# A change to a kernel

A Trainium2 kernel in raw Bass. Each change is traced through the code before it is run; then its result is given, and at the end why.

## The inputs

From the reference program:

~~~python
D_MODEL = 1024
BATCH = 1
SEQ = 256
DEPTH = 2
CHUNK = 64
Q_BLOCK = 128
HEAD_DIM = 64
EPS = 1e-6
NEG_INF = -1e30
A_HEADS = 8
A_KV_HEADS = 2
A_GROUP = A_HEADS // A_KV_HEADS
A_WINDOW = 128
A_WIN_CHUNKS = A_WINDOW // CHUNK
B_HEADS = 8
IDX_HEADS = 8
IDX_DIM = 32
TOPK_MAX = 256
C_HEADS = 8
C_Q_LORA = 384
C_KV_LORA = 256
C_NOPE = 64
C_ROPE = 32
C_V = 64
ROPE_BASE = 10000.0
NUM_BUCKETS = 32
MAX_DISTANCE = 128
N_BRANCH = 3
BRANCH_W = A_HEADS * HEAD_DIM
XA_HEADS = 4
XA_HEAD_DIM = D_MODEL // XA_HEADS
N_MEM = 256
D_FF = 3584
N_EXPERTS = 8
TOP_K_EXPERTS = 2
IN_SPLITS = (A_HEADS * HEAD_DIM, A_KV_HEADS * HEAD_DIM, A_KV_HEADS * HEAD_DIM,
             B_HEADS * HEAD_DIM, HEAD_DIM, HEAD_DIM,
             IDX_HEADS * IDX_DIM, IDX_DIM, IDX_HEADS,
             C_Q_LORA, C_KV_LORA, C_ROPE,
             N_BRANCH * D_MODEL)
IN_COLS = sum(IN_SPLITS)
kernel_name = "chunk_causal_hybrid_gated_mixers_moe"
~~~

The reference program's inputs, by name, type and shape:

~~~text
x: float32 [1, 256, 1024]
mem: float32 [1, 256, 1024]
rel_bias: float32 [32, 16]
norm_mix: float32 [2, 1024]
w_in: float32 [2, 1024, 5448]
sinks: float32 [2, 8]
mla_q_norm: float32 [2, 384]
mla_kv_norm: float32 [2, 256]
mla_w_uq: float32 [2, 384, 768]
mla_w_ukv: float32 [2, 256, 1024]
w_branch: float32 [2, 3, 512, 1024]
w_out: float32 [2, 1024, 1024]
norm_xa: float32 [2, 1024]
norm_mem: float32 [2, 1024]
xa_wq: float32 [2, 1024, 1024]
xa_wkv: float32 [2, 1024, 2048]
xa_wo: float32 [2, 1024, 1024]
norm_ffn: float32 [2, 1024]
ffn_w_gu: float32 [1, 1024, 7168]
ffn_w_down: float32 [1, 3584, 1024]
moe_w_router: float32 [1, 1024, 8]
moe_b_router: float32 [1, 8]
moe_w_gu: float32 [1, 8, 1024, 7168]
moe_w_down: float32 [1, 8, 3584, 1024]
final_norm: float32 [1024]
~~~

## The kernel

This version passes the check below. Parts that the changes do not touch are left out, as marked.

~~~python
from contextlib import ExitStack, contextmanager
import numpy as np
import concourse.bass as bass
from concourse import mybir
F32 = mybir.dt.float32
F32R = mybir.dt.float32r
I32 = mybir.dt.int32
ALU = mybir.AluOpType
ACT = mybir.ActivationFunctionType
AX = mybir.AxisListType
P = 128
S = 256
NT = S // P
D = 1024
# ... lines 15 to 26 left out
F = 3584
E = 8
# ... lines 29 to 35 left out
RAW = 2048
PIECE_SLOTS = 4
PIECE = 1024
UNITS = F // 512 * 6
# ... lines 40 to 45 stand in the diff
    c[:, C_IOTA:C_IOTA + P] = np.arange(P)[None, :]
    c[:, C_TRI:C_TRI + P] = np.arange(P)[:, None] < np.arange(P)[None, :]
    c[:, C_ONES:C_ONES + P] = 1.0
    inv = np.float32(10000.0) ** (-np.arange(0, C_ROPE, 2, dtype=np.float32) / np.float32(C_ROPE))
    ang = np.arange(S, dtype=np.float32)[:, None] * inv[None, :].astype(np.float32)
    for t in range(NT):
# ... lines 52 to 57 stand in the diff
    nf = np.maximum(n, 1).astype(np.float32)
    scaled = np.log(nf / np.float32(exact)) / np.float32(np.log(128 / exact)) * np.float32(half - exact)
    large = np.minimum(exact + scaled.astype(np.int32), half - 1)
    bucket = np.where(rel > 0, half, 0) + np.where(n < exact, n, large)
    onehot = (np.arange(BUCKETS)[:, None] == bucket[None, :]).astype(np.float32)
    return c, onehot
class Tally:
    def __init__(self, nc, ctx, known):
        self.nc, self.ctx, self.known = nc, ctx, known
        self.total, self.steps, self.per_trip = {}, {}, {}
# ... lines 68 to 73 left out
        self.total[s] = 0
        self.names[s] = name
        return s
    def mark(self, sem, *step, by=1):
        self.total[sem] += by
        self.last = (self.names[sem], self.total[sem], self.loop)
        if step:
            self.steps[step] = self.last
        return by
    def same(self, *step):
        self.steps[step] = self.last
# ... lines 85 to 87 left out
    def at(self, *step):
        if self.known is None:
            return 1
        name, value, loop = self.known[0][step]
        if loop is None or loop != self.loop:
            return value
        return (self.pair if name in self.by_pair else self.i) * self.known[1][(loop, name)] + value
    @contextmanager
    def perhaps(self):
        after = dict(self.total)
        yield
        self.total = after
    def previous(self, *step):
        if self.known is None:
            return 1
        name, value, loop = self.known[0][step]
        per_trip = self.known[1][(loop, name)]
        return self.i * per_trip + (value - per_trip)
    def final(self, *step):
        if self.known is None:
            return 1
        name, value, loop = self.known[0][step]
        return value + (self.known[2][loop] - 1) * self.known[1][(loop, name)]
    @contextmanager
    def trips(self, eng, loop, n):
        before = dict(self.total)
# ... lines 114 to 118 left out
        for sem in self.total:
# ... lines 120 to 124 left out
    def pairs(self, eng, loop, n):
        before = dict(self.total)
# ... lines 127 to 132 left out
        for sem in self.total:
# ... lines 134 to 137 left out
class Columns:
    def __init__(self, name, source, rows, col, width, number, unit0, piece0):
        self.name, self.width, self.number = name, width, number
# ... lines 141 to 144 left out
        self.units, self.pieces = [], []
        for k0 in range(0, kt, per_unit):
            ku = min(per_unit, kt - k0)
# ... lines 148 to 154 left out
    blocks, units, pieces, order = {}, [], [], []
    segments = []
    number = 0
    def product(l, name, source, rows, col, cols, step=512):
# ... lines 159 to 193 left out
BLOCKS = [(c, min(WIDE, F - c)) for c in range(0, F, WIDE)]
def mixer_stream(gu, down):
    out = []
    def columns(name, col, width, first):
        ku = RAW // width
        for k in range(0, KD, ku):
            out.append((name, gu, P * k, ku, first + col, width))
    def down_units(col, width):
        for row in range(col, col + width, 256):
            out.append(("D", down, row, 2, 0, D))
    for j, (col, width) in enumerate(BLOCKS):
# ... lines 205 to 210 left out
def trunk(nc, a, out, consts, onehot, known):
    with ExitStack() as ctx:
        tally = Tally(nc, ctx, known)
        mark, same, now, at, previous, final = tally.mark, tally.same, tally.now, tally.at, tally.previous, tally.final
        blocks, units, pieces, order, segments = plan(a)
        room = [nc.sbuf_base if not callable(nc.sbuf_base) else nc.sbuf_base()]
        room[0] = (room[0] + 31) // 32 * 32
        def place(name, shape, dt=F32, offset=None):
            size = int(np.prod(shape[1:])) * 4
            if offset is None:
                offset = room[0]
                room[0] += (size + 31) // 32 * 32
            return nc.alloc_sbuf_tensor_at(name, shape, dt, offset=offset)
# ... lines 224 to 227 left out
        region = room[0]
# ... lines 229 to 232 left out
        biasA_at = room[0]
        biasA = place("biasA", [P, A_H, S])
        biasB = place("biasB", [P, B_H, S])
        cst = place("cst", [P, N_CONST])
# ... lines 237 to 243 left out
        K1 = 1024
# ... lines 245 to 305 left out
        tab = place("tab", [P, 2, E + 2, 4], offset=region + 27 * K1)
        cur = place("cur", [P, 2, 4], offset=region + 27 * K1 + 512)
        gate_back = place("gate_back", [P, 2], offset=region + 27 * K1 + 576)
        rt = place("rt", [P, 12, NT, E], offset=region + 28 * K1)
        r_raw = place("r_raw", [P, KD, E], offset=region + 29 * K1)
        r_hi = place("r_hi", [P, KD, E], F32R, offset=region + 29 * K1 + 256)
        r_lo = place("r_lo", [P, KD, E], F32R, offset=region + 29 * K1 + 512)
# ... lines 313 to 318 stand in the diff
        raw_loaded = [sem(f"raw{i}_loaded") for i in range(RAW_SLOTS)]
        gain_loaded = [sem(f"gain{i}_loaded") for i in range(2)]
        bank_full = [sem(f"bank{b}_full") for b in range(8)]
        act_freed = [sem(f"bank{b}_freed_by_act") for b in range(8)]
        dve_freed = [sem(f"bank{b}_freed_by_dve") for b in range(8)]
        freed = (act_freed, dve_freed)
        bias_stored = sem("bias_stored")
        bias_loaded = sem("bias_loaded")
        choice_ready = sem("choice_ready")
# ... lines 328 to 333 stand in the diff
        tally.by_pair.update(("gather_full", "gather_high", "gather_low", "xg_moved", "xg_moved_low"))
        half_ready = sem("half_ready")
# ... lines 336 to 350 left out
        piece_used = sem("piece_used")
# ... lines 352 to 364 left out
        vector_step = sem("vector_step")
        y_high = sem("y_high")
        x_loaded = [sem(f"x{q}_loaded") for q in range(2)]
        ident_loaded = sem("ident_loaded")
        first_gain_loaded = sem("first_gain_loaded")
        xg_moved = sem("xg_moved")
# ... lines 371 to 376 stand in the diff
            return ap.rearrange("p (h k) -> p h k", h=n)
        def load_unit(sp, n, src, size, l_base=None, m=None):
            slot = n % RAW_SLOTS
            if n >= RAW_SLOTS:
                if m is None:
                    sp.wait_ge(low_ready, last_piece[n - RAW_SLOTS] + 1)
                else:
                    sp.wait_ge(low_ready, now(low_ready, l_base + 2 * (m - RAW_SLOTS) + 2))
            sp.dma_start(raw[:, slot, 0:size].rearrange("p (k n) -> p k n", k=src.shape[1]), src).then_inc(
                raw_loaded[slot], mark(raw_loaded[slot], "raw", n, by=16))
        last_piece = {}
        for blk in order:
            for p_, (u, *_) in enumerate(blk.pieces):
                last_piece[u] = blk.piece0 + p_
        for u0, p0, trips in segments:
            for m in range(UNITS * trips):
                last_piece[u0 + m] = p0 + 2 * m + 1
        class Splitter:
            def __init__(self, eng, high):
                self.eng, self.high, self.next = eng, high, 0
            def one(self, p, unit, off, size):
                slot, ps = unit % RAW_SLOTS, p % PIECE_SLOTS
                src = raw[:, slot, off:off + size]
                if self.high:
                    if off == 0:
                        self.eng.wait_ge(raw_loaded[slot], at("raw", unit))
                    if p >= PIECE_SLOTS:
                        self.eng.wait_ge(piece_used, now(piece_used, p - PIECE_SLOTS + 1))
                    self.eng.activation(whi[:, ps, 0:size], src, ACT.Copy).then_inc(high_ready, mark(high_ready, "high", p))
# ... lines 406 to 490 left out
        def fill(pe, b, reader):
            if tally.total[b, "act"]:
                pe.wait_ge(act_freed[b], now(act_freed[b], tally.total[b, "act"]))
            if tally.total[b, "dve"]:
                pe.wait_ge(dve_freed[b], now(dve_freed[b], tally.total[b, "dve"]))
            tally.total[b, reader] += 1
        MIXERS = {
# ... lines 498 to 505 left out
        def dense_pe(pe, turn_rest, turn_next):
# ... lines 507 to 538 left out
            def columns(p, b0, i, half=None):
                piece(p, [(hT_hi[:, 2 * i + c, t * P:(t + 1) * P], hT_lo[:, 2 * i + c, t * P:(t + 1) * P], c, b0 + t,
                               i == 0 and c == 0, i == 3 and c == 1) for c in range(2) for t in range(NT)],
                      half)
# ... lines 543 to 584 left out
            def pieces(p, n):
                for q in range(p, p + n):
                    sp_.one(q, U0 + (q - P0) // 2, PIECE * ((q - P0) % 2), PIECE)
# ... lines 588 to 611 left out
            def pieces(p, n):
                for q in range(p, p + n):
                    sp_.one(q, U0 + (q - P0) // 2, PIECE * ((q - P0) % 2), PIECE)
# ... lines 615 to 653 left out
        def gather_pe(pe, g, which):
# ... lines 655 to 657 left out
            for n_ in (0, 2):
                if which == "next":
                    for b in GATHER[n_:n_ + 2]:
                        j = 3 if b in (0, 2) else 2
                        if b < 2:
                            pe.wait_ge(act_freed[b], at(g, "silu", j, b))
                        else:
                            pe.wait_ge(dve_freed[b], at(g, "act", j, b - 2))
                for q in range(2):
                    b = GATHER[n_ + q]
                    for low in range(2):
                        for t in range(NT):
                            if low:
                                pe.wait_ge(norm_ready, at("h_lo", t))
                            for i in range(2):
                                k = 2 * (n_ + q) + i
                                src = h_lo[:, t] if low else h_hi[t]
# ... lines 675 to 694 stand in the diff
            l, u0, p0, trips, rnd = MIXERS[g]
            for b in GATHER:
                if tally.total[b, "act"]:
# ... lines 698 to 705 stand in the diff
                          stop=True).then_inc(bank_full[4 + nb], mark(bank_full[4 + nb], g, "empty", nb))
            gather_pe(pe, g, "first")
            keep_busy(pe, 6, 12)
            with tally.pairs(pe, g, trips) as (expert, second):
                q = [0]
                def piece(acts, parts, ends):
                    p = p0 + q[0]
                    q[0] += 1
                    pe.wait_ge(high_ready, at("high", p))
# ... lines 715 to 720 left out
                    for c, (k, b, first, last) in enumerate(parts):
                        wl = wlo[:, p % PIECE_SLOTS, 512 * c:512 * c + 512]
                        ins = pe.matmul(bank[b][:, :], hi[:, k, 0:P], wl, start=False, stop=last)
                        if ends and last and c == 0:
                            ins.then_inc(bank_full[4], mark(bank_full[4], g, "out0"))
                    ins.then_inc(piece_used, mark(piece_used, "used", p))
                def columns(name, j, first=0, last=None):
                    b0 = 0 if name == "G" else 2
                    width = BLOCKS[j][1]
                    if first == 0:
                        for c in range(width // 512):
                            fill(pe, b0 + c, "act" if name == "G" else "dve")
                    per = PIECE // width
                    for i in list(range(KD // per))[first:last]:
                        if name == "G" and j == 0 and i % 2 == 0:
                            pe.wait_ge(gather_low, tally.pair * 4 + at(g, "gathered", "first", max(i // 2, 1)))
                        if per == 1:
                            parts = [(i, b0 + c, i == 0, i == KD - 1) for c in range(2)]
                        else:
                            parts = [(per * i + c, b0, per * i + c == 0, per * i + c == KD - 1) for c in range(per)]
                        piece((xg_hi, xg_lo), parts, False)
                    same(g, name, j)
                def down(j, first=0, last=None):
# ... lines 744 to 751 stand in the diff
                        k = parts[0][2] + i
                        ends = j == len(BLOCKS) - 1 and i == n - 1
# ... lines 754 to 762 left out
                for j in range(N):
                    columns("G", j)
                    if j:
# ... lines 766 to 779 stand in the diff
                        with pe.If(second > 0):
                            gather_pe(pe, g, "next")
# ... lines 782 to 785 left out
                same(g, "out1")
                with pe.If(second < 1):
                    pe.wait_ge(xg_moved, at(g, "moved", 0))
# ... lines 789 to 798 stand in the diff
                for n_, b in enumerate(GATHER):
                    act.wait_ge(gather_full, at(g, "gather", which, n_))
                    act.activation(xg_hi[:, 2 * n_:2 * n_ + 2], heads(bank[b][:, :], 2),
                                   ACT.Copy).then_inc(gather_high, mark(gather_high, "hi", g, "gather", which, n_))
            def move_second():
# ... lines 804 to 814 stand in the diff
            with tally.pairs(act, g, trips) as (expert, second):
                q = [0]
                def pieces(n):
                    for _ in range(n):
                        sp_.one(p0 + q[0], u0 + q[0] // 2, PIECE * (q[0] % 2), PIECE)
                        q[0] += 1
                def high_hidden(j):
                    for c, (b, col, k) in enumerate(hid_parts(j)):
                        act.wait_ge(bank_full[b], at(g, "hid", j, c))
                        act.activation(hidTw_hi[:, k:k + 4], heads(bank[b][:, :], 4), ACT.Copy).then_inc(
                            high_copied, mark(high_copied, "hi", g, "hid", j, c))
                def silu(j):
                    act.wait_ge(piece_used, at(g, "G", j))
                    for c in range(BLOCKS[j][1] // 512):
# ... lines 829 to 839 stand in the diff
                pieces(2)
                for j in (1, 2):
# ... lines 842 to 851 left out
                with act.If(second > 0):
                    high_gathered("next")
# ... lines 854 to 860 stand in the diff
                if which == "next":
                    dve.tensor_copy(gate_back[:, :], cur[:, 0, 2:4]).then_inc(expert_step, mark(expert_step, g, "gate back", which))
                    dve.wait_ge(expert_step, at(g, "gate back", which))
                dve.tensor_copy(cur[:, :, :], row).then_inc(expert_step, mark(expert_step, g, "cur", which))
            def find_places(which, t, q):
                if which == "next":
                    dve.wait_ge(expert_step, at(g, "cur", which))
                place_of = cur[:, q, t:t + 1] if which == "next" else tab[:, rnd, q, t:t + 1]
                dve.tensor_scalar(pick[:, t, q * P:(q + 1) * P], cst[:, C_IOTA:C_IOTA + P], place_of, None,
                                  ALU.is_equal).then_inc(expert_step, mark(expert_step, g, "pick", which))
            def low_gathered(which):
                for n_, b in enumerate(GATHER):
# ... lines 873 to 891 stand in the diff
                for q in range(2):
                    find_places("first", t, q)
            meanwhile()
            find_row("first", tab[:, rnd, 0:2, :])
            low_gathered("first")
            with tally.pairs(dve, g, trips) as (e, second):
                q = [0]
                def pieces(n):
                    for _ in range(n):
                        sp_.one(p0 + q[0], u0 + q[0] // 2, PIECE * (q[0] % 2), PIECE)
                        q[0] += 1
                def low_hidden(j):
                    for c, (b, col, k) in enumerate(hid_parts(j)):
                        dve.wait_ge(high_copied, at("hi", g, "hid", j, c))
                        dve.tensor_tensor(hidTw_lo[:, k:k + 4], heads(bank[b][:, :], 4), hidTw_hi[:, k:k + 4].bitcast(F32),
                                          ALU.subtract).then_inc(dve_freed[b], mark(dve_freed[b], "lo", g, "hid", j, c))
                def act_times_up(j):
                    dve.wait_ge(piece_used, at(g, "U", j))
                    for c in range(BLOCKS[j][1] // 512):
                        cs = slice(512 * c, 512 * c + 512)
# ... lines 912 to 924 stand in the diff
                find_row("next", tab[:, rnd, bass.ds(e + 1, 2), :])
                for t in range(NT):
# ... lines 927 to 947 left out
                    low_gathered("next")
                with dve.If(second < 1):
# ... lines 950 to 958 stand in the diff
        def route(dve):
            dve.wait_ge(bank_full[7], at("logits_turned"))
            dve.wait_ge(router_loaded, at("r_b"))
            for t in range(NT):
                dve.scalar_tensor_tensor(rt[:, 0, t], bank[7][:, t * E:(t + 1) * E], rstd(1, "ffn", t), r_bias[:, :],
                                         ALU.mult, ALU.add).then_inc(*((dve_freed[7], mark(dve_freed[7], "logits")) if t else
                                                                       (vector_step, mark(vector_step))))
            dve.wait_ge(dve_freed[7], at("logits"))
            def step(ins):
                ins.then_inc(vector_step, mark(vector_step))
                dve.wait_ge(vector_step, tally.total[vector_step])
            for t in range(NT):
                dve.max(rt[:, 8, t], rt[:, 0, t]).then_inc(vector_step, mark(vector_step))
            dve.wait_ge(vector_step, tally.total[vector_step])
            dve.tensor_scalar(rs[:, 4:6].unsqueeze(2), rt[:, 8, :, 0:1], -1.0, None, ALU.mult).then_inc(
                top_ready, mark(top_ready, "top"))
            step(dve.memset(rt[:, 8, :, 2:8], -TAKEN))
            for t in range(NT):
                dve.match_replace(rt[:, 1, t], rt[:, 8, t], rt[:, 0, t], TAKEN).then_inc(vector_step, mark(vector_step))
            dve.wait_ge(vector_step, tally.total[vector_step])
            dve.tensor_scalar(rt[:, 5], rt[:, 1], 0.5 * TAKEN, None, ALU.is_lt).then_inc(choice_ready, mark(choice_ready, "chosen"))
            dve.wait_ge(choice_ready, at("chosen"))
# ... lines 981 to 984 left out
            step(dve.reciprocal(rs[:, 8:10], rs[:, 6:8]))
            gates_of = rs[:, 8:10].unsqueeze(2).to_broadcast([P, NT, E])
            for rnd in range(2):
                dve.tensor_tensor(tab[:, rnd, 0:E, 2:4].rearrange("p e t -> p t e"), rt[:, 7], gates_of, ALU.mult).then_inc(
                    vector_step, mark(vector_step))
# ... lines 990 to 997 stand in the diff
                                     ALU.subtract).then_inc(norm_ready, mark(norm_ready, "h_lo", t))
        def route_again(dve):
# ... lines 1000 to 1007 stand in the diff
            sp.dma_start(gain_row[:, :], a["norm_mix"][0:1, :]).then_inc(
                first_gain_loaded, mark(first_gain_loaded, 0, "mix", "gain row", by=16))
            n = 0
            def straight(l):
                nonlocal n
                while units[n] is not None:
                    src, k0, ku, col, width = units[n]
                    view = src.rearrange("(k p) n -> p k n", p=P)[:, k0:k0 + ku, col:col + width]
                    load_unit(sp, n, view, ku * width)
                    n += 1
                    if n == 1:
                        sp.wait_ge(x_loaded[0], at("x_in", 0))
                        sp.dma_start(cst[:, C_IDENT + P:], consts[:, C_IDENT + P:]).then_inc(
                            consts_loaded, mark(consts_loaded, "consts", by=16))
            def dense_gu(j, n, base=None, m0=0, halves=(0, 1, 0, 1), sides=(0, 0, 1, 1)):
                view = a["ffn_w_gu"].rearrange("e (k p) n -> p (e k) n", p=P)
                for m in range(4):
                    src = view[:, 4 * halves[m]:4 * halves[m] + 4, bass.ds(512 * j + F * sides[m], 512)]
                    load_unit(sp, n + m, src, RAW, base, None if base is None else m0 + m)
            def dense_down(k, n, base=None, m0=0):
                view = a["ffn_w_down"].rearrange("e (k p) n -> p (e k) n", p=P)
                for m in range(2):
                    load_unit(sp, n + m, view[:, bass.ds(k + 2 * m, 2), :], RAW, base, None if base is None else m0 + m)
            def expert_trip(g, expert):
# ... lines 1032 to 1038 stand in the diff
            with tally.trips(sp, "dense", J - 1) as i:
                dense_gu(i + 1, U0 + 4, P0 + 8, 0)
                dense_down(4 * i, U0 + 8, P0 + 8, 4)
            for c in range(2):
                load_unit(sp, U0 + UNITS - 2 + c, a["ffn_w_down"].rearrange("e (k p) n -> p (e k) n", p=P)
# ... lines 1044 to 1048 left out
            def store_out(g):
                for t in range(NT):
                    sp.wait_ge(y_normed, at(g, "fin", "y", t))
                    sp.dma_start(out.rearrange("b (t p) d -> p (b t) d", p=P)[:, t:t + 1, :], y_out[:, t:t + 1, :]).then_inc(
                        out_stored, mark(out_stored, g, "out_stored", t, by=16))
            sp.wait_ge(more_known, at("more"))
# ... lines 1055 to 1065 left out
        def _(pool):
# ... lines 1067 to 1129 left out
            for l in range(DEPTH):
# ... lines 1131 to 1154 left out
                if l:
                    pool.wait_ge(bank_full[7], at(l, "X", "S", 1, 7))
                    pool.dma_start(r_raw[:, :, :], a["moe_w_router"][0].rearrange("(k p) e -> p k e", p=P)).then_inc(
                        router_loaded, mark(router_loaded, "r_w", by=16))
                    pool.dma_start(r_bias[:, :], a["moe_b_router"][0].partition_broadcast(P)).then_inc(
                        router_loaded, mark(router_loaded, "r_b", by=16))
                for t in range(NT):
                    normalise(l, "X", t, X_H, smX[:, t])
# ... lines 1163 to 1178 stand in the diff
        def _(act):
            sp_ = Splitter(act, True)
            def square(key, src, dst, col):
                act.activation(dst, src, ACT.Square, accum_out=stats[:, col:col + 1]).then_inc(
# ... lines 1183 to 1193 left out
            def transposed_high(key, hi, kt0, t, b, kts=4):
                act.wait_ge(bank_full[b], at(*key))
                act.activation(hi[:, kt0:kt0 + kts, t * P:(t + 1) * P], heads(bank[b][:, 0:kts * P], kts), ACT.Copy).then_inc(
# ... lines 1197 to 1270 left out
            for l in range(DEPTH):
# ... lines 1272 to 1439 left out
                if l:
                    def high_of_h(t):
                        act.activation(h_hi[t][:, :], h[:, t, :], ACT.Copy, scale=rstd(l, "ffn", t)).then_inc(
# ... lines 1443 to 1446 left out
                    act.activation(logits_T[:, :], bank[0][0:E, 0:S], ACT.Copy).then_inc(
# ... lines 1448 to 1450 left out
                    for t in range(NT):
                        act.activation(rt[:, 6, t], rt[:, 0, t], ACT.Exp, bias=rs[:, 4 + t:5 + t]).then_inc(
                            exp_ready, mark(exp_ready, "rexp", t))
                    act.activation(stats[:, 94:95], stats[:, 95:96], ACT.Silu).then_inc(exp_ready, mark(exp_ready, "silu's table"))
                    mixer_act(act, sp_, "experts")
                else:
                    dense_act(act, sp_)
                sp_.next = segments[l][1] + PIECES * segments[l][2]
# ... lines 1459 to 1466 stand in the diff
            act.wait_ge(more_known, at("more"))
            again = act.value_load(more[0:1, 0:1], min_val=0, max_val=1)
            final_squares("experts")
# ... lines 1470 to 1846 left out
        def _(dve):
            sp_ = Splitter(dve, False)
            def norm_ms(l, name):
                c0, n = cols(l, name)
                key = (l, name)
# ... lines 1852 to 1863 left out
            def norm(l, name, src, dst, g):
                norm_ms(l, name)
                key = (l, name)
# ... lines 1867 to 1896 left out
            def scaled_scores(l, m, t, heads_of, buf, bias, scale):
                nk = NK[t]
                j0 = S - nk
                for b, hs in heads_of:
                    dve.wait_ge(bank_full[b], at(l, m, "S", t, b))
                    step = hs[1] - hs[0]
# ... lines 1903 to 1907 left out
                    src = heads(bank[b][:, 0:n * nk], n)
                    if bias is None:
                        ins = dve.tensor_scalar(dst, src, scale, None, ALU.mult)
                    else:
                        bv = bias[:, :, j0:S].rearrange("p (g two) k -> p two g k", two=2)[:, hs[0] % 2, hs[0] // 2:hs[0] // 2 + n]
                        ins = dve.scalar_tensor_tensor(dst, src, scale, bv, ALU.mult, ALU.add)
# ... lines 1914 to 1981 left out
            def add_to_x(l, name, b, t):
# ... lines 1983 to 1985 left out
                if name == "WO":
                    ins = dve.scalar_tensor_tensor(x[:, t, cs], bank[bk][:, 0:512], 0.5, x[:, t, cs], ALU.mult, ALU.add)
                else:
                    ins = dve.tensor_tensor(x[:, t, cs], bank[bk][:, 0:512], x[:, t, cs], ALU.add)
                ins.then_inc(dve_freed[bk], mark(dve_freed[bk], "merge", l, name, b, t))
            def index_scores(l, t):
                nk = NK[t]
                sc = score[:, t, 0:nk]
                for n_, hh in enumerate([r + 4 * g for r in range(4) for g in range(2)]):
# ... lines 1995 to 1997 left out
                    src = bank[4 + r][:, g * nk:(g + 1) * nk]
# ... lines 1999 to 2001 left out
                    else:
                        ins = dve.scalar_tensor_tensor(sc, src, w_, sc, ALU.mult, ALU.add)
# ... lines 2004 to 2306 left out
def build(fresh, shapes):
    known = None
    for _ in range(2):
        nc = fresh()
        a = {n: nc.dram_tensor(f"in_{n}", shapes[n], F32, kind="ExternalInput").ap() for n in _INS}
        consts = nc.dram_tensor("in_consts", [P, N_CONST], F32, kind="ExternalInput").ap()
        onehot = nc.dram_tensor("in_onehot", [BUCKETS, 384], F32, kind="ExternalInput").ap()
        out = nc.dram_tensor("out", [1, S, D], F32, kind="ExternalOutput").ap()
        tally = trunk(nc, a, out, consts, onehot, known)
# ... lines 2316 to 2325 left out
~~~

## The check

Each version is built for the chip and then run in the instruction-level simulator with its race detector on. The run must end, and the outputs must be finite and agree with the reference within bounds. A version can fail by a data race, a semaphore race, a deadlock, NaN or inf, wrong values, a read of memory that it has not written, or a refusal by the build. The simulator fills memory that was never written with NaN and refuses most reads of bytes that still belong to an earlier tile. The race detector takes semaphore waits and drains, with what follows from them, as order. Queue order serves between TensorE's matmuls and transposes, except in the row-tile case below; on another engine it does not order a compute instruction's write after an earlier compute instruction's read, whatever the distance. It also counts as data races, when nothing orders them, two engines on one PSUM bank and 32-partition quadrant, reads included; two matmuls from different row tiles of one tiling mode into one bank and quadrant; and two Pool instructions in which different Q7 cores both read or both write the same 16 partitions, the cores being counted from each operand's start partition. A wait on an engine's compute instruction covers its earlier compute instructions. Most reads of SBUF or PSUM bytes last written under another tensor's name are refused, padding included.

## Change 1, to the kernel above

~~~diff
--- before.py
+++ after.py
@@ -40,6 +40,8 @@
 PIECES = 2 * UNITS
 C_IDENT, C_IOTA, C_TRI, C_ONES = 0, 128, 256, 384
 C_COS, C_SIN, C_FLIP, N_CONST = 512, 544, 576, 704
+C_ROWS = N_CONST
+N_CONST += E
 def constants():
     c = np.zeros((P, N_CONST), np.float32)
     c[:, C_IDENT:C_IDENT + P] = np.eye(P)
@@ -52,6 +54,7 @@
         c[:, C_COS + 16 * t:C_COS + 16 * t + 16] = np.cos(ang[t * P:(t + 1) * P])
         c[:, C_SIN + 16 * t:C_SIN + 16 * t + 16] = np.sin(ang[t * P:(t + 1) * P])
     c[:, C_FLIP:C_FLIP + P] = np.eye(P)[::-1]
+    c[:, C_ROWS:C_ROWS + E] = P * (np.arange(E)[None, :] + 1)
     rel = np.arange(384) - 255
     half, exact = BUCKETS // 2, BUCKETS // 4
     n = np.abs(rel)
@@ -313,6 +316,12 @@
         r_bias = place("r_bias", [P, E], offset=region + 29 * K1 + 768)
         logits_T = place("logits_T", [E, S], offset=region + 35 * K1)
         rs = place("rs", [P, 16], offset=region + 30 * K1)
+        y_sb = place("y_sb", [P, D], offset=region + 19 * K1)
+        rows = place("rows", [P, NT, 2, D], offset=biasA_at)
+        chosen = place("chosen", [P, 3, NT, 2 * E], offset=region + 30 * K1 + 192)
+        terms = place("terms", [P, 4, NT, E], offset=region + 30 * K1 + 576)
+        row_gate = place("row_gate", [P, 2, NT], offset=region + 30 * K1 + 832)
+        row_at = nc.alloc_sbuf_tensor_at("row_at", [P, 2, NT], mybir.dt.uint32, offset=region + 30 * K1 + 864)
         more = nc.alloc_sbuf_tensor_at("more", [P, 1], I32, offset=region + 30 * K1 + 128)
         assert room[0] <= (nc.sbuf_usable_end if not callable(nc.sbuf_usable_end) else nc.sbuf_usable_end()), room
         sem = tally.semaphore
@@ -328,6 +337,9 @@
         consts_loaded = sem("consts_loaded")
         exp_ready = sem("exp_ready")
         expert_step = sem("expert_step")
+        rows_stored = sem("rows_stored")
+        rows_gathered = sem("rows_gathered")
+        row_step = sem("row_step")
         gather_full = sem("gather_full")
         gather_high = sem("gather_high")
         gather_low = sem("gather_low")
@@ -371,6 +383,7 @@
         xg_moved_low = sem("xg_moved_low")
         y_normed = sem("y_normed")
         bias_dram = nc.dram_tensor("bias_by_difference", [16, 384], F32, kind="Internal")
+        y_rows = nc.dram_tensor("expert_rows", [E * P, D], F32, kind="Internal")
         bank = [ctx.enter_context(nc.psum_tensor(f"bank{b}", [P, 512], F32)) for b in range(8)]
         ident = cst[:, C_IDENT:C_IDENT + P]
         def heads(ap, n):
@@ -675,20 +688,14 @@
                                 ins = pe.matmul(bank[b][:, i * 2 * P:(i + 1) * 2 * P], src[:, k * P:(k + 1) * P], pick[:, t, :],
                                                 start=not low and t == 0 and i == 0, stop=bool(low) and t == NT - 1 and i == 1)
                     ins.then_inc(gather_full, mark(gather_full, g, "gather", which, n_ + q))
-        def back_pe(pe, g, which, t):
-            pe.wait_ge(dve_freed[4], at(g, "y", 0, which))
-            pe.wait_ge(dve_freed[5], at(g, "y", 1, which))
-            for nb in range(2):
-                back_product(pe, g, which, t, nb)
-        def back_product(pe, g, which, t, nb):
-            b = back_bank(which, t, nb)
+        def back_product(pe, g, t, nb):
+            b = back_bank(t, nb)
             fill(pe, b, "dve")
             pe.matmul(bank[b][:, :], scatter[:, t], y_hi[:, 512 * nb:512 * nb + 512], start=True, stop=False)
             pe.matmul(bank[b][:, :], scatter[:, t], y_lo[:, 512 * nb:512 * nb + 512], start=False,
-                      stop=True).then_inc(bank_full[b], mark(bank_full[b], g, "back", which, t, nb))
-        BACK = ((6, 7), (6, 7))
-        def back_bank(which, t, nb):
-            return 2 + nb if which == "last" and t else BACK[t][nb]
+                      stop=True).then_inc(bank_full[b], mark(bank_full[b], g, "back", t, nb))
+        def back_bank(t, nb):
+            return 2 + nb if t else 6 + nb
         def hid_parts(j):
             return [(6 + c, 512 * c, 8 * (j == len(BLOCKS) - 1) + 4 * c) for c in range(BLOCKS[j][1] // 512)]
         def mixer_pe(pe, g):
@@ -698,8 +705,8 @@
                     pe.wait_ge(act_freed[b], now(act_freed[b], tally.total[b, "act"]))
                 if tally.total[b, "dve"]:
                     pe.wait_ge(dve_freed[b], now(dve_freed[b], tally.total[b, "dve"]))
-            fill(pe, 4, "dve")
-            fill(pe, 5, "dve")
+            fill(pe, 4, "act")
+            fill(pe, 5, "act")
             pe.wait_ge(expert_step, at(g, "nothing"))
             for nb in range(2):
                 pe.matmul(bank[4 + nb][:, :], scatter[:, 0], hT_hi[:, 0:2, :], start=True,
@@ -744,8 +751,8 @@
                     parts = hid_parts(j)
                     n = 4 * len(parts)
                     if j == 0 and first == 0:
-                        fill(pe, 4, "dve")
-                        fill(pe, 5, "dve")
+                        fill(pe, 4, "act")
+                        fill(pe, 5, "act")
                     for i in list(range(n))[first:last]:
                         if i % 4 == 0:
                             pe.wait_ge(dve_freed[parts[i // 4][0]], at("lo", g, "hid", j, i // 4))
@@ -766,14 +773,11 @@
                         turn_hidden(j - 1)
                         columns("U", j)
                     else:
-                        back_pe(pe, g, "previous", 0)
                         fill(pe, 5, "act")
                         for t in range(NT):
                             ins = pe.transpose(bank[5][:, t * P:(t + 1) * P], pick[:, t, 0:P].bitcast(F32), ident)
                         ins.then_inc(bank_full[5], mark(bank_full[5], g, "scatter"))
-                        columns("U", j, last=4)
-                        back_pe(pe, g, "previous", 1)
-                        columns("U", j, first=4)
+                        columns("U", j)
                     if j == N - 1:
                         down(j - 1, last=2)
                         turn_hidden(j)
@@ -789,10 +793,13 @@
                     pe.wait_ge(xg_moved_low, at(g, "moved", 1))
                 pe.wait_ge(act_freed[5], at(g, "scatter_out"))
             keep_busy(pe, 0, 9)
+            for nb in range(2):
+                tally.total[4 + nb, "act"] -= 1
+                tally.total[4 + nb, "dve"] += 1
             for t in range(NT):
                 for nb in range(2):
-                    pe.wait_ge(dve_freed[4 + nb], at(g, "y", nb, "last"))
-                    back_product(pe, g, "last", t, nb)
+                    pe.wait_ge(dve_freed[4 + nb], at(g, "y", nb))
+                    back_product(pe, g, t, nb)
         def mixer_act(act, sp_, g):
             l, u0, p0, trips, rnd = MIXERS[g]
             def high_gathered(which):
@@ -804,11 +811,16 @@
                 act.wait_ge(piece_used, at(g, "U", 3))
                 act.activation(xg_hi[:, :, 0:P], xg_hi[:, :, P:2 * P].bitcast(F32), ACT.Copy).then_inc(
                     xg_moved, mark(xg_moved, g, "moved", 0))
-            def take_y(which, full):
+            def take_y(out0, out1):
                 for nb in range(2):
-                    act.wait_ge(full[nb][0], full[nb][1])
+                    act.wait_ge((bank_full[4], piece_used)[nb], (out0, out1)[nb])
+                    act.activation(y_sb[:, 512 * nb:512 * nb + 512], bank[4 + nb][:, :], ACT.Copy).then_inc(
+                        act_freed[4 + nb], mark(act_freed[4 + nb], g, "y out", nb))
+            def last_y(out0, out1):
+                for nb in range(2):
+                    act.wait_ge((bank_full[4], piece_used)[nb], (out0, out1)[nb])
                     act.activation(y_hi[:, 512 * nb:512 * nb + 512], bank[4 + nb][:, :], ACT.Copy).then_inc(
-                        y_high, mark(y_high, g, "y high", nb, which))
+                        y_high, mark(y_high, g, "y high", nb))
             high_gathered("first")
             act.wait_ge(bank_full[4], at(g, "empty", 0))
             act.wait_ge(bank_full[5], at(g, "empty", 1))
@@ -829,11 +841,10 @@
                         act.activation(hidw[:, j % 2, 512 * c:512 * c + 512], bank[c][:, :],
                                        ACT.Silu).then_inc(act_freed[c], mark(act_freed[c], g, "silu", j, c))
                 pieces(3)
-                take_y("previous", [(bank_full[4], previous(g, "out0")), (piece_used, previous(g, "out1"))])
+                take_y(previous(g, "out0"), previous(g, "out1"))
                 pieces(9)
                 silu(0)
                 pieces(2)
-                act.wait_ge(bank_full[BACK[1][1]], at(g, "back", "previous", 1, 1))
                 act.wait_ge(bank_full[5], at(g, "scatter"))
                 act.activation(scatter[:, :, :], heads(bank[5][:, 0:2 * P], 2),
                                ACT.Copy).then_inc(act_freed[5], mark(act_freed[5], g, "scatter_out"))
@@ -854,7 +865,7 @@
                 with act.If(second < 1):
                     move_second()
                 pieces(7)
-            take_y("last", [(bank_full[4], final(g, "out0")), (piece_used, final(g, "out1"))])
+            last_y(final(g, "out0"), final(g, "out1"))
         def mixer_dve(dve, sp_, g, meanwhile=lambda: None):
             l, u0, p0, trips, rnd = MIXERS[g]
             def find_row(which, row):
@@ -873,19 +884,29 @@
                     dve.wait_ge(gather_high, at("hi", g, "gather", which, n_))
                     dve.tensor_tensor(xg_lo[:, 2 * n_:2 * n_ + 2], heads(bank[b][:, :], 2), xg_hi[:, 2 * n_:2 * n_ + 2].bitcast(F32),
                                       ALU.subtract).then_inc(gather_low, mark(gather_low, g, "gathered", which, n_))
-            def take_y(which):
+            def last_y():
                 for nb in range(2):
-                    dve.wait_ge(y_high, at(g, "y high", nb, which))
+                    dve.wait_ge(y_high, at(g, "y high", nb))
                     cs = slice(512 * nb, 512 * nb + 512)
                     dve.tensor_tensor(y_lo[:, cs], bank[4 + nb][:, :], y_hi[:, cs].bitcast(F32), ALU.subtract).then_inc(
-                        dve_freed[4 + nb], mark(dve_freed[4 + nb], g, "y", nb, which))
-            def add_back(which, t):
+                        dve_freed[4 + nb], mark(dve_freed[4 + nb], g, "y", nb))
+            def add_rows():
+                dve.wait_ge(row_step, at(g, "row places"))
+                for i in range(2):
+                    for t in range(NT):
+                        dve.wait_ge(rows_gathered, at(g, "rows", i, t))
+                        if i:
+                            dve.wait_ge(vector_step, at(g, "row added", 0, t))
+                        dve.scalar_tensor_tensor(x[:, t, :], rows[:, t, i, :], row_gate[:, i, t:t + 1], x[:, t, :], ALU.mult,
+                                                 ALU.add).then_inc(vector_step, mark(vector_step, g, "row added", i, t))
+            def add_back(t):
+                dve.wait_ge(vector_step, at(g, "row added", 1, t))
                 for nb in range(2):
-                    b = back_bank(which, t, nb)
-                    dve.wait_ge(bank_full[b], at(g, "back", which, t, nb))
+                    b = back_bank(t, nb)
+                    dve.wait_ge(bank_full[b], at(g, "back", t, nb))
                     cs = slice(512 * nb, 512 * nb + 512)
                     dve.scalar_tensor_tensor(x[:, t, cs], bank[b][:, :], gate_back[:, t:t + 1], x[:, t, cs], ALU.mult,
-                                             ALU.add).then_inc(dve_freed[b], mark(dve_freed[b], g, "added", which, t, nb))
+                                             ALU.add).then_inc(dve_freed[b], mark(dve_freed[b], g, "added", t, nb))
             if g == "experts2":
                 nothing_yet(dve, g)
             for t in range(NT):
@@ -912,13 +933,7 @@
                         dve.wait_ge(act_freed[c], at(g, "silu", j, c))
                         dve.tensor_tensor(hidw[:, j % 2, cs], hidw[:, j % 2, cs], bank[2 + c][:, :], ALU.mult).then_inc(
                             dve_freed[2 + c], mark(dve_freed[2 + c], g, "act", j, c))
-                pieces(3)
-                take_y("previous")
-                pieces(7)
-                add_back("previous", 0)
-                pieces(4)
-                add_back("previous", 1)
-                pieces(6)
+                pieces(20)
                 act_times_up(0)
                 pieces(1)
                 dve.wait_ge(bank_full[5], at(g, "scatter"))
@@ -950,9 +965,10 @@
                     dve.tensor_copy(xg_lo[:, :, 0:P], xg_lo[:, :, P:2 * P].bitcast(F32)).then_inc(
                         xg_moved_low, mark(xg_moved_low, g, "moved", 1))
                 pieces(7)
-            take_y("last")
+            add_rows()
+            last_y()
             for t in range(NT):
-                add_back("last", t)
+                add_back(t)
         def nothing_yet(dve, g):
             dve.memset(gate_back[:, :], 0.0).then_inc(expert_step, mark(expert_step, g, "gate back", "first"))
             dve.memset(scatter[:, :, :].bitcast(F32), 0.0).then_inc(expert_step, mark(expert_step, g, "nothing"))
@@ -990,8 +1006,9 @@
             dve.memset(tab[:, :, E:, :], 4096.0).then_inc(vector_step, mark(vector_step))
             nothing_yet(dve, "experts")
             dve.wait_ge(bank_full[6], at("places"))
-            step(dve.tensor_tensor(tab[:, 0, 0:E, 0:2].rearrange("p e t -> p t e"), bank[6][:, 0:16].rearrange("p (t e) -> p t e", t=NT),
-                                   rt[:, 9], ALU.add))
+            dve.tensor_tensor(tab[:, 0, 0:E, 0:2].rearrange("p e t -> p t e"), bank[6][:, 0:16].rearrange("p (t e) -> p t e", t=NT),
+                              rt[:, 9], ALU.add).then_inc(vector_step, mark(vector_step, "table", 0))
+            dve.wait_ge(vector_step, at("table", 0))
         def split_h(dve, t):
             dve.wait_ge(high_copied, at("h_hi", t))
             dve.scalar_tensor_tensor(h_lo[:, t, :], h[:, t, :], rstd(1, "ffn", t), h_hi[t][:, :].bitcast(F32), ALU.mult,
@@ -1000,8 +1017,8 @@
             dve.tensor_reduce(rs[:, 10:11], bank[6][:, 16:24], AX.X, ALU.max).then_inc(dve_freed[6], mark(dve_freed[6], "ranks"))
             dve.wait_ge(dve_freed[6], at("ranks"))
             dve.tensor_scalar(more[:, :], rs[:, 10:11], P + 0.5, None, ALU.is_gt).then_inc(more_known, mark(more_known, "more"))
-            dve.tensor_scalar(tab[:, 1, 0:E, 0:2], tab[:, 0, 0:E, 0:2], -float(P), None, ALU.add).then_inc(vector_step, mark(vector_step))
-            dve.wait_ge(vector_step, tally.total[vector_step])
+            dve.tensor_scalar(tab[:, 1, 0:E, 0:2], tab[:, 0, 0:E, 0:2], -float(P), None, ALU.add).then_inc(vector_step, mark(vector_step, "table", 1))
+            dve.wait_ge(vector_step, at("table", 1))
         block = ctx.enter_context(nc.Block())
         @block.sync
         def _(sp):
@@ -1032,7 +1049,14 @@
                 l, u0, p0, trips, rnd = MIXERS[g]
                 stream = mixer_stream(a["moe_w_gu"][0], a["moe_w_down"][0])
                 for m, (_, src, row, ku, col, width) in enumerate(stream):
+                    if m == 9:
+                        block = y_rows.ap().rearrange("(e p) d -> p e d", p=P)[:, bass.ds(expert, 1), :]
+                        for nb in range(2):
+                            sp.wait_ge(act_freed[4 + nb], at(g, "y out", nb))
+                        sp.dma_start(block, y_sb[:, :].unsqueeze(1)).then_inc(rows_stored, mark(rows_stored, g, "row block", by=16))
                     view = src[bass.ds(expert, 1)].rearrange("e (k p) n -> p (e k) n", p=P)[:, row // P:row // P + ku, col:col + width]
+                    if m == 15:
+                        sp.wait_ge(rows_stored, at(g, "row block"))
                     load_unit(sp, u0 + m, view, ku * width, p0, m)
             straight(0)
             dense_gu(0, U0, halves=(0, 0, 1, 1), sides=(0, 1, 0, 1))
@@ -1163,16 +1187,59 @@
                 power((l, "ffn"), cols(l, "ffn"))
             pool.wait_ge(norm_ready, at(1, "ffn", "h", 1, 1))
             load_gain(0, ("fin", "gain"), a["final_norm"])
+            def find_rows(g):
+                rnd = MIXERS[g][4]
+                def step(ins, *key):
+                    ins.then_inc(row_step, mark(row_step, *key))
+                    pool.wait_ge(row_step, tally.total[row_step])
+                pool.wait_ge(vector_step, at("table", rnd))
+                pool.wait_ge(consts_loaded, at("consts"))
+                place_of = tab[:, rnd, 0:E - 1, 0:2].rearrange("p e t -> p t e")
+                gate_of = tab[:, rnd, 0:E - 1, 2:4].rearrange("p e t -> p t e")
+                some = slice(0, E - 1)
+                inside, count, first = (chosen[:, i, :, E:2 * E - 1] for i in range(3))
+                def before(i, d):
+                    return chosen[:, i, :, E - d:2 * E - 1 - d]
+                step(pool.memset(chosen[:, :, :, :], 0.0))
+                step(pool.memset(terms[:, :, :, :], 0.0))
+                step(pool.tensor_scalar(inside, place_of, -0.5, None, ALU.is_gt))
+                step(pool.tensor_scalar(count, place_of, P - 0.5, None, ALU.is_lt))
+                step(pool.tensor_tensor(inside, inside, count, ALU.mult))
+                step(pool.tensor_tensor(count, inside, before(0, 1), ALU.add))
+                step(pool.tensor_tensor(first, count, before(1, 2), ALU.add))
+                step(pool.tensor_tensor(count, first, before(2, 4), ALU.add))
+                step(pool.tensor_scalar(first, count, -1.0, 2.0, ALU.mult, ALU.add))
+                step(pool.tensor_tensor(first, first, inside, ALU.mult))
+                step(pool.tensor_tensor(count, inside, first, ALU.subtract))
+                step(pool.tensor_tensor(terms[:, 0, :, some], place_of, cst[:, C_ROWS:C_ROWS + E - 1].unsqueeze(1).to_broadcast([P, NT, E - 1]),
+                                        ALU.add))
+                step(pool.tensor_tensor(terms[:, 1, :, some], terms[:, 0, :, some], count, ALU.mult))
+                step(pool.tensor_tensor(terms[:, 0, :, some], terms[:, 0, :, some], first, ALU.mult))
+                step(pool.tensor_tensor(terms[:, 2, :, some], gate_of, first, ALU.mult))
+                step(pool.tensor_tensor(terms[:, 3, :, some], gate_of, count, ALU.mult))
+                for n_ in (4, 2, 1):
+                    step(pool.tensor_tensor(terms[:, :, :, 0:n_], terms[:, :, :, 0:n_], terms[:, :, :, n_:2 * n_], ALU.add))
+                step(pool.tensor_copy(row_at[:, :, :], terms[:, 0:2, :, 0]))
+                step(pool.tensor_copy(row_gate[:, :, :], terms[:, 2:4, :, 0]))
+                same(g, "row places")
+                pool.wait_ge(rows_stored, final(g, "row block"))
+                for i in range(2):
+                    for t in range(NT):
+                        pool.indirect_dma_start(rows[:, t, i, :], None, y_rows.ap(),
+                                                bass.IndirectOffsetOnAxis(ap=row_at[:, i, t:t + 1], axis=0)).then_inc(
+                                                    rows_gathered, mark(rows_gathered, g, "rows", i, t, by=16))
             def final_power(g):
                 c = FIN_COLS[g]
                 for t in range(NT):
                     pool.wait_ge(mean_ready, at(g, "fin", "ms", t))
                     pool.tensor_tensor(stats[:, c + 4 + t:c + 5 + t], stats[:, c + 2 + t:c + 3 + t], stats[:, 95:96],
                                        ALU.pow).then_inc(rstd_ready, mark(rstd_ready, g, "fin", "rstd", t))
+            find_rows("experts")
             pool.wait_ge(more_known, at("more"))
             again = pool.value_load(more[0:1, 0:1], min_val=0, max_val=1)
             final_power("experts")
             with tally.perhaps(), pool.If(again > 0):
+                find_rows("experts2")
                 final_power("experts2")
             pool.drain()
         @block.scalar
@@ -1459,8 +1526,8 @@
             def final_squares(g):
                 for t in range(NT):
                     for nb in range(2):
-                        b = back_bank("last", t, nb)
-                        act.wait_ge(dve_freed[b], at(g, "added", "last", t, nb))
+                        b = back_bank(t, nb)
+                        act.wait_ge(dve_freed[b], at(g, "added", t, nb))
                         cs = slice(512 * nb, 512 * nb + 512)
                         act.activation(y_junk[:, t, cs], x[:, t, cs], ACT.Square, accum_out=half_sq(0, nb, t)).then_inc(
                             squares_ready, mark(squares_ready, g, "fin", "ssq", nb, t))
~~~

### Trace

1. Hunks in order.
- Constants: `C_ROWS = 704`, `N_CONST` 712; `c[:, C_ROWS + e] = 128*(e+1)`.
- Placements: `y_sb` (4 KiB, region+19K), `rows` (16 KiB on biasA/biasB), `chosen`, `terms`, `row_gate`, `row_at` in region+30K.
- Semaphores `rows_stored`, `rows_gathered`, `row_step`; DRAM `y_rows` [1024, 1024].
- PE: `back_pe` and in-loop back products go; banks 4 and 5 become act-read, the last one dve-read.
- Act: `take_y` copies banks 4/5 to `y_sb`; `last_y` makes `y_hi`; one wait before the scatter copy goes.
- DVE: in-loop `take_y`/`add_back` go; `add_rows` and one final `add_back` come after the loop.
- Routing: steps "table" 0 and 1 are named.
- SP: row block store at m == 9, wait at m == 15.
- Pool: `find_rows` with arithmetic and four indirect gathers.
- `final_squares` uses the new bank names.

2. Constants and placement. `consts` and `cst` both take shape from `N_CONST`, and the load `cst[:, C_IDENT + P:]` covers columns 704 to 711; Pool waits "consts". SBUF grows by 32 bytes. `chosen` is 3*2*16*4 = 384 bytes (192 to 576), `terms` 256 (to 832), `row_gate` 16 (to 848), `row_at` 864 to 880: no overlap with `rs` (0 to 64) or `more` (128). biasA plus biasB are 2*8192 bytes, equal to `rows`. What else occupies region+19K is left out.

3. Are block numbers consistent? Trip e stores the previous output, that of expert e-1, to block e. Expert e therefore lies at rows 128*(e+1), which is `C_ROWS`. Trip 0 stores the "empty" product, scatter zero times finite hT: zeros. With E = 8 trips blocks 0 to 7 are all written and expert 7 goes through `last_y` and scatter. A token with no expert in 0..6 gets index 0 and gate 0: row 0, zero. No unwritten row is read.

4. Prefix arithmetic. `inside` is columns 8..14; `before(0,1)` reads 7..13, with column 7 zero from the memset; shifts 2 and 4 reach columns 6 and 4, zero too. The inclusive count c is 1 or 2 where inside (top 2). `first = (2-c)*inside`, `count = inside-first` is the second choice. Terms column 7 stays zero, and the halvings 4, 2, 1 sum eight columns. Place + 128*(e+1) is at most 127 + 896 = 1023. In the second round -128 places pass the same test. Each Pool instruction is waited by `step` before the next, so neither same-engine hazards nor the Q7 warning of the Trainium skill bites.

5. PE banks 4 and 5. Initial `fill(pe, 4, "act")` and `fill(pe, 5, "act")` hold the empty product; trip 0's `take_y` frees each. Bank 5 then goes transpose fill, "scatter_out", fill for `down`; bank 4 has one fill per trip. Each fill waits for the preceding act increment. After the loop the unfreed fill is moved from act to dve by the -1/+1, and PE waits `at(g, "y", nb)` before banks are reused. Counts agree.

6. Is scatter overwritten while read, with the wait on "back","previous" gone? Its in-loop readers went too; the empty products are awaited by `at(g, "empty", 0)` and 1. Act's next scatter copy follows bank_full[5], whose transpose followed `fill(pe, 5, "act")`, hence the former copy. Closed. `gate_back` in the last trip receives expert 7's gates from `cur`, which the final `add_back` wants.

7. `y_sb` reuse and deadlock. SP waits "y out" at m == 9; act reaches `take_y` after three pieces, units 0 and 1, already issued. The outputs it awaits belong to the previous trip. No cycle. SP waits `rows_stored` before loading unit 15, and act must see unit 15's and later loads before it enters the next trip, so the next `y_sb` write follows the store's read. `rows_stored` rises 16 per trip with each increment awaited before the next; Pool's `final` is 128 in the first round. Ordered for DRAM as well.

8. DVE pieces: 3+7+4+6 = 20 equals `pieces(20)`. Pool's wait on "table" 0 follows earlier DVE bias reads printed in `scaled_scores`, so `rows` may overwrite biasA. In the second round Pool first passes `final_power("experts")`, which waits for the mean; the squares behind it wait on the additions that used `rows` and `row_gate`. The exact mean writer is left out.

9. The gathers. Pool issues, with no wait between,
`pool.indirect_dma_start(rows[:, t, i, :], ...).then_inc(rows_gathered, mark(..., by=16))`
for (i,t) = (0,0), (0,1), (1,0), (1,1): recorded values 16, 32, 48, 64 on one semaphore. DVE's `add_rows` does `dve.wait_ge(rows_gathered, at(g, "rows", i, t))`, thus 16, 32, 48, 64 in turn, and reads `rows[:, t, i, :]` after each. Does the value 16 mean the first gather landed? Neither the row index semaphore nor anything else on Pool holds back the second gather until the first completes. Does the queue order them? The Trainium skill's DMA page says that DMAs through one engine or queue are not ordered in completion, and that two in-flight DMAs sharing a semaphore can fill one another's count. So 16 can be met by increments of (0,1), or by a mixture.

10. Does anything close it? `dve.wait_ge(row_step, at(g, "row places"))` covers only the arithmetic before the gathers. The wait for 64 would cover all four, but it comes at the fourth read. `vector_step` waits order only DVE's own x updates. The neighbouring kernel code gives separate semaphores to concurrent loads: `x_loaded` has one per q, and `first_gain_loaded` and `ident_loaded` stand apart. `rows_gathered` does not. Its first wait at 16 can be satisfied by different increments, on every build that keeps four DMAs in flight. The check's order comes from waits and drains, and there are none between gathers.

11. Remaining operands. `row_at` is uint32 from an fp32 tensor_copy on Pool; gathers are issued from GpSimd, the permitted engine. Pool touches no PSUM. `add_rows` uses a [P,1] fp32 scalar with SBUF inputs all at partition 0. `add_back(t)` waits for "row added" 1, t before its x update.

12. Ranking. Arithmetic, bank accounting, store order and row coverage hold. The fault met first is the shared `rows_gathered`: intermediate waits of 16, 32 and 48 with four unordered gathers. It is a semaphore race, with a data race on `rows` as its consequence. The remaining doubt is whether the detector takes same-queue gathers as completing in order. The forecast is a failure as a semaphore race.

Verdict before the run: it fails with a semaphore race (chance of passing: 27 in 100).

### Result

The version failed with a semaphore race.

~~~text
SemaphoreRace: DVE (I-13988) waits for semaphore $139 rows_gathered >= 16, which can be met by Pool (I-1439) (incremented it to 16) and also by Pool (I-1448) (incremented it to 64): on hardware the wait may pass after either.
~~~

## Trying a fix

Steps 9 and 10 already found this. DVE's wait for `rows_gathered >= 16` is satisfiable by Pool's I-1439, at 16, or by I-1448, at 64. A repair can make DVE count all four gathers before reading `rows`; one wait in `add_rows` for the last recorded value supplies that without further semaphores.

~~~diff
--- before.py
+++ after.py
@@ -893,7 +893,7 @@
             def add_rows():
                 dve.wait_ge(row_step, at(g, "row places"))
+                dve.wait_ge(rows_gathered, at(g, "rows", 1, NT - 1))
                 for i in range(2):
                     for t in range(NT):
-                        dve.wait_ge(rows_gathered, at(g, "rows", i, t))
                         if i:
                             dve.wait_ge(vector_step, at(g, "row added", 0, t))
~~~

The single wait is for 64 in the first round and 128 in the second, so every gather of the round is needed, in whatever order they land. Second-round increments follow Pool's wait in `final_power("experts")`, likely ordered after DVE's first-round wait. No count or space changes. `rows_stored` already has a wait between stores. What remains is a fault hidden behind the race, above all in the left-out users of the bytes under `y_sb` and `rows`. Chance of passing: 72 in 100.

The patched version passed the check.

The pass confirms that one wait for the last recorded value closes the race and that no second fault stood behind it in the check; the patched version was not run on a chip. The patch cures the fault. It gives up the start of DVE's first additions before all four gathers have landed, which one semaphore per gather would keep. The forecast calls the ordering of the second round's increments after DVE's first wait only likely; it rests partly on left-out lines, among them the writer of `mean_ready`.

## Why change 1 failed

The deciding rule is in the Trainium skill's DMA page: DMAs on one queue are not ordered in completion, and two in flight on one semaphore can fill each other's count, so only the full total proves that any one has landed. Before the change the expert outputs were not gathered by DMA: each back product had its own `bank_full` increment from TensorE.

On a chip. With 16 reached by parts of several gathers, DVE can read rows that have not landed; the DMA page reports stale data from this sharing on trn2. Such a chip run is not run here.

The trace in hindsight. The forecast of a semaphore race was right, and steps 9 and 10 decided it. Step 12's doubt, whether the detector takes same-queue gathers as completing in order, is settled: it does not.

Step 10's "The neighbouring kernel code gives separate semaphores to concurrent loads" is too general: `router_loaded` takes the `r_w` and `r_b` loads back to back. The printed DVE wait there is for the later value, `at("r_b")`, which is the form that the patched version uses for the gathers.

Steps 2 and 8 left the neighbours of region+19K and the mean's writer open, as left-out lines.

To carry over. When a change issues several DMAs on one semaphore without a wait between them, check that every consumer waits for the full total, or that each DMA has its own semaphore.
